# A change to a kernel

A Trainium2 kernel in Tile for eight cores. Each change is traced through the code before it is run; then its result is given, and at the end why.

## The inputs

From the reference program:

~~~python
D_MODEL = 2048
BATCH = 1
SEQ = 256
DEPTH = 1
GRID_W = 64
CTX_LEN = 256
DA_HEADS = 8
DA_HEAD_DIM = 64
DA_V = 2 * DA_HEAD_DIM
MLA_HEADS = 8
MLA_Q_RANK = 512
MLA_KV_RANK = 256
MLA_NOPE = 128
MLA_ROPE = 64
MLA_V = 128
MLA_SCALE = (MLA_NOPE + MLA_ROPE) ** -0.5
ROPE_DIM = 64
ROPE_THETA = 10000.0
FFN_HIDDEN = -(-8 * D_MODEL // (3 * 256)) * 256
Q_BLOCK = 128
EPS = 1e-6
DA_Q_W = DA_HEADS * 2 * DA_HEAD_DIM
DA_K_W = DA_HEADS * 2 * DA_HEAD_DIM
DA_V_W = DA_HEADS * DA_V
_IN_SIZES = (DA_Q_W, DA_K_W, DA_V_W, MLA_Q_RANK, MLA_KV_RANK, MLA_ROPE, D_MODEL, D_MODEL)
_IN_SPLITS = tuple(sum(_IN_SIZES[:i + 1]) for i in range(len(_IN_SIZES) - 1))
IN_W = sum(_IN_SIZES)
kernel_name = "hybrid_diffattn_mla_gated_dit_block"
_drawn_inputs = setup_float32
def setup_float32(seed: int = 0) -> dict:
    key = jax.random.key(0)
    ks = jax.random.split(key, 22)
    f32 = jnp.float32
    def w(k, shape, fan_in):
        return jax.random.normal(k, shape, f32) * fan_in ** -0.5
    def gain(k, shape):
        return 1.0 + 0.02 * jax.random.normal(k, shape, f32)
    return {
        "x": jax.random.normal(ks[0], (BATCH, SEQ, D_MODEL), f32),
        "c": jax.random.normal(ks[1], (BATCH, D_MODEL), f32),
        "ctx": jax.random.normal(ks[2], (BATCH, CTX_LEN, D_MODEL), f32),
        "c_ctx": jax.random.normal(ks[3], (D_MODEL,), f32),
        "w_ada": w(ks[4], (DEPTH, D_MODEL, 6 * D_MODEL), D_MODEL),
        "b_ada": 0.01 * jax.random.normal(ks[5], (DEPTH, 6 * D_MODEL), f32),
        "norm1_g": gain(ks[6], (DEPTH, D_MODEL)),
        "norm2_g": gain(ks[7], (DEPTH, D_MODEL)),
        "w_in": w(ks[8], (DEPTH, D_MODEL, IN_W), D_MODEL),
        "da_lambda": 0.1 * jax.random.normal(ks[9], (DEPTH, 4, DA_HEAD_DIM), f32),
        "da_subln_g": gain(ks[10], (DEPTH, DA_V)),
        "mla_q_norm_g": gain(ks[11], (DEPTH, MLA_Q_RANK)),
        "mla_kv_norm_g": gain(ks[12], (DEPTH, MLA_KV_RANK)),
        "w_uq": w(ks[13], (DEPTH, MLA_Q_RANK, MLA_HEADS * (MLA_NOPE + MLA_ROPE)), MLA_Q_RANK),
        "w_ukv": w(ks[14], (DEPTH, MLA_KV_RANK, MLA_HEADS * (MLA_NOPE + MLA_V)), MLA_KV_RANK),
        "w_o_da": w(ks[15], (DEPTH, DA_HEADS * DA_V, D_MODEL), DA_HEADS * DA_V),
        "w_o_mla": w(ks[16], (DEPTH, MLA_HEADS * MLA_V, D_MODEL), MLA_HEADS * MLA_V),
        "w_out": w(ks[17], (DEPTH, D_MODEL, D_MODEL), D_MODEL),
        "w_ffn_gate": w(ks[18], (DEPTH, D_MODEL, FFN_HIDDEN), D_MODEL),
        "w_ffn_up": w(ks[19], (DEPTH, D_MODEL, FFN_HIDDEN), D_MODEL),
        "w_ffn_down": w(ks[20], (DEPTH, FFN_HIDDEN, D_MODEL), FFN_HIDDEN),
        "final_norm_g": gain(ks[21], (D_MODEL,)),
    }
def setup_float32(seed=0):
    import zlib
    import numpy as np
    out = dict(_drawn_inputs(seed))
    spreads = {}
    factors = {'b_ada': 3.789,
     'norm1_g': 8.0,
     'norm2_g': 3.873,
     'da_lambda': 8.0,
     'da_subln_g': 24.118,
     'mla_q_norm_g': 8.0,
     'mla_kv_norm_g': 8.0,
     'final_norm_g': 7.496}
    for name, (base, spread) in spreads.items():
        noise = np.random.default_rng([zlib.crc32(name.encode()), seed]).standard_normal(out[name].shape)
        drawn = base * np.exp(spread * noise) if base else spread * noise
        out[name] = __import__('jax').numpy.asarray(drawn.astype(out[name].dtype))
    for name, factor in factors.items():
        out[name] = (out[name] * factor).astype(out[name].dtype)
    return out
def setup_inputs():
    return {k: jnp.asarray(v).astype(jnp.bfloat16) for k, v in setup_float32(0).items()}
~~~

## The kernel

This version passes the check below.

~~~python
import contextlib
import numpy as np
import concourse.bass as bass
from concourse import mybir
BF = mybir.dt.bfloat16
F16 = mybir.dt.float16
F32 = mybir.dt.float32
AF = mybir.ActivationFunctionType
ALU = mybir.AluOpType
AX = mybir.AxisListType
EPS = 1e-6
MLA_SCALE = (128 + 64) ** -0.5
DA_SCALE = 64 ** -0.5
CORES = ("core_a", "core_b", "hbm")
GROUPS = [list(range(8))]
def input_shard_spec():
    return {
        "x": (None, None, CORES),
        "ctx": (None, None, CORES),
        "w_uq": (None, None, CORES),
        "w_ukv": (None, None, CORES),
        "w_o_da": (None, None, CORES),
        "w_o_mla": (None, None, CORES),
        "w_out": (None, None, CORES),
        "w_ffn_gate": (None, None, CORES),
        "w_ffn_up": (None, None, CORES),
        "w_ffn_down": (None, CORES, None),
        "norm1_g": (None, CORES),
        "norm2_g": (None, CORES),
        "final_norm_g": (CORES,),
    }
def _tables():
    t = np.arange(256)
    inv = 10000.0 ** (-np.arange(16, dtype=np.float32) / 16)
    row = (t // 64).astype(np.float32)
    col = (t % 64).astype(np.float32)
    cos = np.zeros((64, 256), np.float32)
    sin = np.zeros((64, 256), np.float32)
    for d in range(64):
        pos = row if d < 32 else col
        cos[d] = np.cos(pos * inv[d % 16])
        sin[d] = np.sin(pos * inv[d % 16])
    return cos, sin
def kernel(tc, ins, outs):
    nc = tc.nc
    out = outs[0]
    V, S, G, T = nc.vector, nc.scalar, nc.gpsimd, nc.tensor
    SP = nc.sync
    cos_np, sin_np = _tables()
    d_id = nc.inline_tensor(np.eye(128, dtype=np.float16), name="c_id")
    d_cst = nc.inline_tensor(np.concatenate([cos_np, sin_np], axis=1).astype(np.float16), name="c_cst")
    SYNC = mybir.DependencyInfo(mybir.DependencyClass.Sync, mybir.DependencyReason.DATA)
    chain = []
    def gated(inst, gate):
        if gate is not None:
            tc.add_manual_dep(inst.ins, gate.ins.name, SYNC, reason="an exchange goes first")
        return inst
    def bulk(inst, gate=None):
        gated(inst, gate)
        if len(chain) >= 3:
            tc.add_manual_dep(inst.ins, chain[-3].ins.name, SYNC, reason="keep the DMA queues short for the exchanges")
        chain.append(inst)
        return inst
    with contextlib.ExitStack() as es:
        P = es.enter_context(tc.sbuf_pool(name="P", bufs=1))
        W2 = es.enter_context(tc.sbuf_pool(name="W2", bufs=2))
        PS = es.enter_context(tc.psum_pool(name="PS", bufs=8))
        Ep = es.enter_context(tc.sbuf_pool(name="E", bufs=1))
        ET = mybir.EngineType
        es.enter_context(tc.manual_schedule(engines={ET.SP, ET.PE, ET.Activation, ET.DVE, ET.Pool}))
        def ps(shape, dt=F32):
            return PS.tile(shape, dt, tag="ps", name="ps")
        class Exchange:
            def __init__(self, dsts):
                self.dsts, self.i, self.incs = dsts, 0, []
                self.cc = es.enter_context(contextlib.ExitStack())
                self.h = self.cc.enter_context(tc.collective(replica_groups=GROUPS, shared_outs=dsts, sems=len(dsts)))
            def send(self, src, **pat):
                n_ = len(self.incs)
                pat = pat or dict(repeat="R p f -> S p R f")
                self.incs.append(self.h.remote_dma_broadcast_einops(self.dsts[n_], src, remote_sem=self.h.sems[n_], **pat))
            def wait(self, n=None):
                end = len(self.incs) if n is None else self.i + n
                while self.i < end:
                    self.h.wait_inc(self.h.sems[self.i], self.incs[self.i], acquire=[self.dsts[self.i]])
                    self.i += 1
            def close(self):
                self.wait()
                self.cc.close()
        pid_sp = SP.partition_id()
        xo = P.tile([128, 4, 256], BF, name="xo")
        for i, n_ in ((2, "x"), (0, "ctx")):
            S.dma_start(out=xo[:, i:i + 2, :], in_=ins[n_][0].rearrange("(t p) c -> p t c", p=128))
        id16 = P.tile([128, 128], F16, name="id16")
        S.dma_start(out=id16[:], in_=d_id[:, :])
        stgc = P.tile([32, 128], BF, name="stgc")
        G.dma_start(out=stgc[0:16, :], in_=ins["c"][0, :].rearrange("(k p) -> k p", p=128))
        G.dma_start(out=stgc[16:32, :], in_=ins["c_ctx"][:].rearrange("(k p) -> k p", p=128))
        stgb = P.tile([14, 128], BF, name="stgb")
        S.dma_start(out=stgb[12:14, :], in_=ins["norm1_g"][0, :].rearrange("(b p) -> b p", p=128))
        ssa = P.tile([128, 8, 4], F32, name="ssa")
        hT = Ep.tile([128, 2, 2, 8, 256], F16, name="hT", offset=86528)
        lata = Ep.tile([128, 2, 8, 256], F16, name="lata", offset=102912)
        omla = P.tile([128, 8, 256], BF, name="omla")
        odaa = P.tile([128, 8, 256], BF, name="odaa")
        ma = Ep.tile([128, 2, 8, 256], BF, name="ma", offset=57344)
        ua = P.tile([128, 2, 8, 257], BF, name="ua")
        sta2 = P.tile([128, 8, 2], F32, name="sta2")
        xa = Exchange([ssa[:]] + [hT[:, i // 2, i % 2] for i in range(4)] + [lata[:, 1], lata[:, 0], omla[:], odaa[:], ma[:, 0], ma[:, 1], ua[:, 0], ua[:, 1], sta2[:]])
        stg = P.tile([9, 128], BF, name="stg")
        lam1 = P.tile([1, 4, 64], BF, name="lam1")
        mhalf = P.tile([128, 4], F32, name="mhalf")
        V.memset(mhalf[:], -0.5)
        onesb = P.tile([128, 1], BF, name="onesb")
        V.memset(onesb[:], 1.0)
        ones16 = P.tile([128, 128], BF, name="ones16")
        V.memset(ones16[:], 1.0)
        wd5 = Ep.tile([128, 2048], BF, name="wd5", offset=65536)
        V.memset(wd5[64:128, :], 0.0)
        hh = P.tile([128, 6, 256], BF, name="hh")
        V.memset(hh[64:128, 5, :], 0.0)
        for dst, src in (
            (lam1[:], ins["da_lambda"][0:1, :, :]),
            (stg[0:2, :], ins["norm2_g"][0, :].rearrange("(b p) -> b p", p=128)),
            (stg[2:3, :], ins["da_subln_g"][0:1, :]),
            (stg[3:7, :], ins["mla_q_norm_g"][0, :].rearrange("(s p) -> s p", p=128)),
            (stg[7:9, :], ins["mla_kv_norm_g"][0, :].rearrange("(s p) -> s p", p=128)),
        ):
            G.dma_start(out=dst, in_=src)
        w_ada, w_in = ins["w_ada"], ins["w_in"]
        def ada_load(j, off, gates=(None, None)):
            t = Ep.tile([128, 16, 256], BF, name=f"ada{j}", offset=off)
            for h in range(2):
                bulk(SP.dma_start(
                    out=t[:, 8 * h:8 * h + 8, :],
                    in_=w_ada[0, 1024 * h:1024 * h + 1024, bass.ds(pid_sp * 256 + j * 2048, 256)].rearrange("(k p) c -> p k c", p=128),
                ), gates[h])
            return t
        def win_load(name, c0, stride, n, off, gate=None, halves=None):
            t = Ep.tile([128, 16, n], BF, name=name, offset=off)
            halves = halves or (2 if n > 128 else 1)
            for h in range(halves):
                r = 2048 // halves
                bulk(SP.dma_start(
                    out=t[:, 16 // halves * h:16 // halves * (h + 1), :],
                    in_=w_in[0, r * h:r * (h + 1), bass.ds(pid_sp * stride + c0, n)].rearrange("(k p) c -> p k c", p=128),
                ), gate if h == 0 else None)
            return t
        ada = {}
        ada[1] = ada_load(1, 0)
        SP.dma_start(
            out=stgb[0:12, :],
            in_=ins["b_ada"][0, :].rearrange("(j c) -> j c", j=6)[:, bass.ds(pid_sp * 256, 256)].rearrange("j (b p) -> j b p", p=128),
        )
        def to_columns(rows, n, name):
            pv = ps([128, n], BF)
            T.transpose(pv[:], rows[:], ident[0:n, 0:n])
            v = P.tile([128, n], F32, name=name)
            V.tensor_copy(v[:], pv[:])
            return v
        ident = P.tile([128, 128], BF, name="ident")
        V.tensor_copy(ident[:], id16[:])
        ssx = P.tile([128, 4], F32, name="ssx")
        def own_stats(i):
            junk = W2.tile([128, 256], BF, name="junk")
            return V.scalar_tensor_tensor(junk[:], xo[:, i, :], 1.0, xo[:, i, :], op0=ALU.mult, op1=ALU.mult, accum_out=ssx[:, i:i + 1])
        def warm(n):
            p = ps([128, 256])
            for _ in range(n):
                T.matmul(p[:], ident[:], xo[:, 0, :], start=True, stop=True)
        for i in (2, 3, 0, 1):
            stats_done = own_stats(i)
        vecc = to_columns(stgc, 32, "vecc")
        cth = P.tile([128, 32], F32, name="cth")
        S.activation(cth[:], vecc[:], AF.Tanh, scale=0.5)
        xa.send(ssx[:])
        xa.wait()
        ada[0] = ada_load(0, 8192, (None, stats_done))
        wlat = win_load("wlat", 3072, 128, 128, 40960)
        csil = P.tile([128, 16, 2], F16, name="csil")
        cs2 = P.tile([128, 32], F32, name="cs2")
        V.scalar_tensor_tensor(cs2[:], cth[:], 1.0, vecc[:], op0=ALU.add, op1=ALU.mult)
        V.tensor_scalar(csil[:].rearrange("p k s -> p s k"), cs2[:].rearrange("p (s k) -> p s k", s=2), 0.5, None, op0=ALU.mult)
        csf = P.tile([128, 16], F32, name="csf")
        V.tensor_scalar(csf[:], cs2[:, 0:16], 0.5, None, op0=ALU.mult)
        def ada_mv(j, n, ks=range(16), pp=None):
            pp = pp or [ps([128, 2]) for _ in range(2)]
            for b in range(2):
                for k in ks:
                    T.matmul(pp[b][:, 0:n], ada[j][:, k, b * 128:(b + 1) * 128], csil[:, k, 0:n], start=(k == 0), stop=(k == 15))
            return pp
        msx = P.tile([128, 4], F32, name="msx")
        V.tensor_reduce(msx[:], ssa[:].rearrange("p r t -> p t r"), axis=AX.X, op=ALU.add)
        V.tensor_scalar(msx[:], msx[:], 1.0 / 2048, EPS, op0=ALU.mult, op1=ALU.add)
        rsx = P.tile([128, 4], F32, name="rsx")
        G.tensor_tensor(rsx[:], msx[:], mhalf[:], op=ALU.pow)
        vecb = to_columns(stgb, 14, "vecb")
        bada, g1n = vecb[:, 0:12].rearrange("p (j b) -> p j b", j=6), vecb[:, 12:14]
        modm = P.tile([128, 2, 2, 2], F32, name="modm")
        bt = P.tile([128, 2], F32, name="bt")
        V.tensor_scalar(bt[:], bada[:, 1, :], 1.0, None, op0=ALU.add)
        pp = ada_mv(1, 2)
        dgx = P.tile([128, 4, 128], F16, name="dgx")
        for i in (2, 3, 0, 1):
            V.tensor_scalar(dgx[:, i, :], id16[:], rsx[:, i:i + 1], None, op0=ALU.mult)
        for b in range(2):
            V.tensor_scalar(modm[:, :, 0, b], pp[b][:, 0:2], bt[:, b:b + 1], g1n[:, b:b + 1], op0=ALU.add, op1=ALU.mult)
        pp = ada_mv(0, 2, range(8))
        pt = [ps([128, 512]) for _ in range(2)]
        for i in (2, 3, 0, 1):
            for b in range(2):
                T.matmul(pt[b][:, i * 128:(i + 1) * 128], xo[:, i, b * 128:(b + 1) * 128], dgx[:, i, :], start=True, stop=True)
        ada_mv(0, 2, range(8, 16), pp)
        for b in range(2):
            V.tensor_scalar(modm[:, :, 1, b], pp[b][:, 0:2], bada[:, 0, b:b + 1], None, op0=ALU.add)
        hb = Ep.tile([128, 2, 2, 256], F16, name="hb", offset=113664)
        for st in range(2):
            src = [pt[b][:, (1 - st) * 256:(1 - st) * 256 + 256] for b in range(2)]
            V.tensor_scalar(hb[:, st, 0, :], src[0], modm[:, st, 0, 0:1], modm[:, st, 1, 0:1], op0=ALU.mult, op1=ALU.add)
            hb_done = S.activation(hb[:, st, 1, :], src[1], AF.Identity, bias=modm[:, st, 1, 1:2], scale=modm[:, st, 0, 1:2])
        for i in range(4):
            xa.send(hb[:, i // 2, i % 2, :])
        xa.wait()
        wk = win_load("wk", 1024, 128, 128, 45056, hb_done, 2)
        wuqr = Ep.tile([128, 4, 192], BF, name="wuqr", offset=125440)
        bulk(SP.dma_start(out=wuqr[:], in_=ins["w_uq"][0].rearrange("(s p) c -> p s c", p=128)))
        wukvr = Ep.tile([128, 2, 256], BF, name="wukvr", offset=127488)
        SP.dma_start(out=wukvr[:], in_=ins["w_ukv"][0].rearrange("(s p) c -> p s c", p=128))
        vecg = to_columns(stg, 9, "vecg")
        g2n, gda, gql, gkl = vecg[:, 0:2], vecg[:, 2:3], vecg[:, 3:7], vecg[:, 7:9]
        gda8 = P.tile([128, 1], F32, name="gda8")
        V.tensor_scalar(gda8[:], gda, 0.8, None, op0=ALU.mult)
        lprod = P.tile([1, 2, 64], F32, name="lprod")
        lr = lam1[:].rearrange("p (a b) d -> p a b d", b=2)
        V.tensor_tensor(lprod[:], lr[:, :, 0, :], lr[:, :, 1, :], op=ALU.mult)
        lsum = P.tile([1, 2], F32, name="lsum")
        V.tensor_reduce(lsum[:], lprod[:], axis=AX.X, op=ALU.add)
        lexp = P.tile([1, 2], F32, name="lexp")
        S.activation(lexp[:], lsum[:], AF.Exp)
        nl1 = P.tile([1, 1], F32, name="nl1")
        V.scalar_tensor_tensor(nl1[:], lexp[:, 1:2], -0.2, lexp[:, 0:1], op0=ALU.add, op1=ALU.subtract)
        one1 = P.tile([1, 128], F32, name="one1")
        V.memset(one1[:], 1.0)
        warm(18)
        pl = ps([128, 1])
        T.matmul(pl[:], one1[:], nl1[:], start=True, stop=True)
        nlam = P.tile([128, 1], F32, name="nlam")
        V.tensor_copy(nlam[:], pl[:])
        def proj(w, c0, m, st):
            p = ps([128, 256])
            for b in range(2):
                for R in range(8):
                    T.matmul(p[0:m, :], w[:, 2 * R + b, c0:c0 + m], hT[:, st, b, R, :], start=(b == 0 and R == 0), stop=(b == 1 and R == 7))
            return p
        lat = Ep.tile([128, 2, 256], F16, name="lat", offset=117760)
        kT = Ep.tile([128, 512], F16, name="kT", offset=118784)
        qT = Ep.tile([128, 256], F16, name="qT", offset=122880)
        vda = Ep.tile([128, 4, 128], BF, name="vda", offset=119808)
        p = proj(wlat, 0, 128, 0)
        S.copy(lat[:, 1, :], p[:])
        p = proj(wlat, 0, 128, 1)
        lat_done = V.tensor_copy(lat[:, 0, :], p[:])
        xa.send(lat[:, 1, :])
        xa.send(lat[:, 0, :])
        xa.wait()
        cstt = P.tile([128, 512], F16, name="cstt")
        bulk(SP.dma_start(out=cstt[0:64, :], in_=d_cst[:, :]), lat_done)
        cosT, sinT = cstt[:, 0:256], cstt[:, 256:512]
        rot = P.tile([128, 128], F16, name="rot")
        rotv, idv = (t[:].rearrange("p (g h s) -> p g h s", h=2, s=16) for t in (rot, id16))
        V.tensor_scalar(rotv[:, :, 0, :], idv[:, :, 1, :], -1.0, None, op0=ALU.mult)
        V.tensor_copy(rotv[:, :, 1, :], idv[:, :, 0, :])
        wuq = P.tile([128, 4, 192], F16, name="wuq")
        wukv = P.tile([128, 2, 256], F16, name="wukv")
        wv = win_load("wv", 2048, 128, 128, 49152, None, 2)
        wq = win_load("wq", 0, 128, 128, 53248, None, 2)
        wga = win_load("wga", 3904, 256, 256, 69632)
        wgb = win_load("wgb", 3904 + 2048, 256, 256, 77824)
        womla = P.tile([128, 8, 256], BF, name="womla")
        bulk(SP.dma_start(out=womla[:], in_=ins["w_o_mla"][0, :, :].rearrange("(k p) c -> p k c", p=128)))
        woda = P.tile([128, 8, 256], BF, name="woda")
        bulk(SP.dma_start(out=woda[:], in_=ins["w_o_da"][0, :, :].rearrange("(k p) c -> p k c", p=128)))
        wout = P.tile([128, 16, 256], BF, name="wout")
        for h in range(2):
            bulk(SP.dma_start(out=wout[:, 8 * h:8 * h + 8, :], in_=ins["w_out"][0, 1024 * h:1024 * h + 1024, :].rearrange("(k p) c -> p k c", p=128)))
        ada[2] = ada_load(2, 0)
        def rope_raw(psrc, m):
            raw = W2.tile([128, 256], F16, name="rraw", bufs=3)
            S.copy(raw[0:m, :], psrc)
            return raw
        def rope_rot(raw, m):
            pr = ps([128, 256])
            T.matmul(pr[0:m, :], rot[0:m, 0:m], raw[0:m, :], start=True, stop=True)
            return pr[0:m, :]
        def rope_mix(dst, pa, pr, m):
            t1 = W2.tile([128, 256], F32, name="rt1")
            t2 = W2.tile([128, 256], F32, name="rt2")
            V.tensor_tensor(t1[0:m, :], pa, cosT[0:m, :], op=ALU.mult)
            V.tensor_tensor(t2[0:m, :], pr, sinT[0:m, :], op=ALU.mult)
            V.tensor_tensor(dst, t1[0:m, :], t2[0:m, :], op=ALU.add)
        latx = lata[:, 1]
        for i in range(4):
            V.tensor_scalar(wuq[:, i, :], wuqr[:, i, :], gql[:, i:i + 1], None, op0=ALU.mult)
        pkx, pkc = ps([128, 256]), ps([128, 256])
        for h in range(2):
            for st, p in ((0, pkx), (1, pkc)):
                for k in range(8 * h, 8 * h + 8):
                    T.matmul(p[:], wk[:, k, :], hT[:, st, k % 2, k // 2, :], start=(k == 0), stop=(k == 15))
        rawk = rope_raw(pkx[:], 128)
        S.copy(kT[:, 0:256], pkc[:])
        for i in range(2):
            S.activation(wukv[:, i, :], wukvr[:, i, :], AF.Copy, scale=gkl[:, i:i + 1])
        skv = Ep.tile([128, 2, 2, 256], BF, name="sqkv", offset=113664)
        V.tensor_tensor(skv[:], lata[:, :, 4:6, :], lata[:, :, 4:6, :], op=ALU.mult)
        pqr = ps([64, 256])
        for i in range(4):
            T.matmul(pqr[:], wuq[:, i, 128:192], latx[:, i, :], start=(i == 0), stop=(i == 3))
        rawq = rope_raw(pqr[:], 64)
        pqn = ps([128, 256])
        for i in range(4):
            T.matmul(pqn[:], wuq[:, i, 0:128], latx[:, i, :], start=(i == 0), stop=(i == 3))
        qn = Ep.tile([128, 256], F16, name="qn", offset=123392)
        S.copy(qn[:], pqn[:])
        S.copy(cstt[64:128, :], cstt[0:64, :])
        pkvs = []
        for t in range(4):
            if t % 2 == 0:
                pk2 = ps([128, 2, 256])
            for i in range(2):
                T.matmul(pk2[:, t % 2, :], lata[:, t // 2, 4 + i, (t % 2) * 128:(t % 2) * 128 + 128], wukv[:, i, :],
                         start=(t % 2 == 0 and i == 0), stop=(t % 2 == 1 and i == 1))
            pkvs.append(pk2[:, t % 2, :])
        pst = ps([128, 4])
        for t in range(4):
            for i in range(2):
                T.matmul(pst[:, t:t + 1], skv[:, t // 2, i, (t % 2) * 128:(t % 2) * 128 + 128], onesb[:], start=(i == 0), stop=(i == 1))
        msl = P.tile([128, 6], F32, name="msl")
        rl = P.tile([128, 6], F32, name="rl")
        V.tensor_scalar(msl[:, 2:6], pst[:], 1.0 / 256, EPS, op0=ALU.mult, op1=ALU.add)
        G.tensor_tensor(rl[:, 2:6], msl[:, 2:6], mhalf[:, 0:4], op=ALU.pow)
        kr = Ep.tile([64, 512], F16, name="kr", offset=124416)
        V.tensor_copy(kr[:, 0:256], lata[0:64, 0, 6, :])
        prkr = rope_rot(latx[:, 6, :], 64)
        rope_mix(kr[:, 256:512], latx[0:64, 6, :], prkr, 64)
        vml = Ep.tile([128, 4, 128], BF, name="vml", offset=120832)
        kn = Ep.tile([128, 512], F16, name="kn", offset=121856)
        ktks = []
        for t in range(4):
            ktk = W2.tile([128, 128], F16, name="ktk", bufs=4)
            V.tensor_scalar(ktk[:], pkvs[t][:, 0:128], rl[:, 2 + t:3 + t], None, op0=ALU.mult)
            ktks.append(ktk)
            v = (t + 2) % 4
            S.activation(vml[:, v, :], pkvs[v][:, 128:256], AF.Copy, scale=rl[:, 2 + v:3 + v])
        pr = rope_rot(rawq, 64)
        qr = Ep.tile([64, 256], F16, name="qr", offset=123904)
        rope_mix(qr[:], rawq[0:64, :], pr, 64)
        prk = rope_rot(rawk, 128)
        sq = Ep.tile([128, 4, 256], BF, name="sqq", offset=111104)
        S.activation(sq[:], latx[:, 0:4, :], AF.Square)
        def smax_exp(psc, scale):
            mx = W2.tile([128, 1], F32, name="mx", bufs=6)
            V.tensor_reduce(mx[:], psc[:], axis=AX.X, op=ALU.max)
            nb = W2.tile([128, 1], F32, name="nb", bufs=6)
            V.tensor_scalar(nb[:], mx[:], scale, -1.0, op0=ALU.mult, op1=ALU.mult)
            pe = W2.tile([128, 512], BF, name="pe", bufs=6)
            sm = W2.tile([128, 1], F32, name="sm", bufs=6)
            S.activation(pe[:], psc[:], AF.Exp, bias=nb[:], scale=scale, accum_out=sm[:])
            return pe, sm
        def smax_diag(sm, extra):
            r = W2.tile([128, 1], F32, name="rr", bufs=6)
            V.reciprocal(r[:], sm[:])
            dg = W2.tile([128, 128], BF, name="dg", bufs=6)
            if extra is None:
                V.tensor_scalar(dg[:], ident[:], r[:], None, op0=ALU.mult)
            else:
                V.tensor_scalar(dg[:], ident[:], r[:], extra[:], op0=ALU.mult, op1=ALU.mult)
            return dg
        def transpose_probs(parts, name, off, both_act=False):
            aT = Ep.tile([128, 4, 256], BF, name=name, offset=off)
            for h in range(2):
                pa = ps([128, 2, 256])
                for kk in range(2):
                    kt = 2 * h + kk
                    for t in range(2):
                        for i, (pe, dg) in enumerate(parts[t]):
                            T.matmul(pa[:, kk, t * 128:(t + 1) * 128], pe[:, kt * 128:(kt + 1) * 128], dg[:],
                                     start=(i == 0), stop=(i == len(parts[t]) - 1))
                if h == 0 and not both_act:
                    V.tensor_copy(aT[:, 0:2, :], pa[:])
                else:
                    S.copy(aT[:, 2 * h:2 * h + 2, :], pa[:])
            return aT
        tg = P.tile([128, 4, 256], BF, name="tg")
        gps = {}
        def gate(i, w, c, k0, k1):
            if k0 == 0:
                gps[i] = ps([128, 256])
            for k in range(k0, k1):
                T.matmul(gps[i][:], w[:, k, c * 128:(c + 1) * 128], hT[:, 0, k % 2, k // 2, :], start=(k == 0), stop=(k == 15))
            if k1 == 16:
                S.activation(tg[:, i, :], gps[i][:], AF.Tanh, scale=0.5)
        pvs = ps([128, 4, 128])
        def vproj(h, i):
            for k in range(8 * h, 8 * h + 8):
                T.matmul(pvs[:, i, :], hT[:, 1 - i // 2, k % 2, k // 2, (i % 2) * 128:(i % 2) * 128 + 128], wv[:, k, :],
                         start=(i == 0 and k == 0), stop=(i == 3 and k == 15))
            if h == 1 and i == 3:
                S.copy(vda[:], pvs[:])
        for i in range(4):
            vproj(0, i)
        ptk = ps([128, 512], F16)
        for t in range(4):
            T.transpose(ptk[:, t * 128:(t + 1) * 128], ktks[t][:], id16[:])
        V.tensor_copy(kn[:], ptk[:])
        rope_mix(kT[:, 256:512], rawk[:], prk, 128)
        vproj(1, 0)
        vproj(1, 1)
        pst = ps([128, 2])
        for t in range(2):
            for i in range(4):
                T.matmul(pst[:, t:t + 1], sq[:, i, t * 128:(t + 1) * 128], onesb[:], start=(i == 0), stop=(i == 3))
        V.tensor_scalar(msl[:, 0:2], pst[:], 1.0 / 512, EPS, op0=ALU.mult, op1=ALU.add)
        G.tensor_tensor(rl[:, 0:2], msl[:, 0:2], mhalf[:, 0:2], op=ALU.pow)
        rq = P.tile([128, 2], F32, name="rq")
        V.tensor_scalar(rq[:], rl[:, 0:2], MLA_SCALE, None, op0=ALU.mult)
        vproj(1, 2)
        vproj(1, 3)
        psm = []
        for t in range(2):
            psc = ps([128, 512])
            T.matmul(psc[:], qn[:, t * 128:(t + 1) * 128], kn[:], start=True, stop=False)
            T.matmul(psc[:], qr[:, t * 128:(t + 1) * 128], kr[:], start=False, stop=True)
            psm.append(psc)
        em = [smax_exp(psm[t], rq[:, t:t + 1]) for t in range(2)]
        pq = ps([128, 256])
        for k in range(16):
            T.matmul(pq[:], wq[:, k, :], hT[:, 0, k % 2, k // 2, :], start=(k == 0), stop=(k == 15))
        raw = rope_raw(pq[:], 128)
        gate(0, wga, 0, 0, 4)
        dm = [smax_diag(em[t][1], None) for t in range(2)]
        pr = rope_rot(raw, 128)
        rope_mix(qT[:], raw[:], pr, 128)
        aTm = transpose_probs([[(em[t][0], dm[t])] for t in range(2)], "aTm", 127488, True)
        def da_scores(t):
            r = []
            for s in range(2):
                psc = ps([128, 512])
                T.matmul(psc[:], qT[64 * s:64 * s + 64, t * 128:(t + 1) * 128], kT[64 * s:64 * s + 64, :], start=True, stop=True)
                r.append(psc)
            return r
        gate(0, wga, 0, 4, 8)
        ed = [smax_exp(p, DA_SCALE) for t in range(2) for p in da_scores(t)]
        gate(0, wga, 0, 8, 16)
        po = ps([128, 256])
        for kt in range(4):
            T.matmul(po[:], vml[:, kt, :], aTm[:, kt, :], start=(kt == 0), stop=(kt == 3))
        oml = P.tile([128, 256], BF, name="oml")
        S.copy(oml[:], po[:])
        xa.send(oml[:])
        dd = [smax_diag(ed[i][1], nlam if i % 2 else None) for i in range(4)]
        gate(1, wga, 1, 0, 16)
        gate(2, wgb, 0, 0, 8)
        aT = transpose_probs([[(ed[2 * t][0], dd[2 * t]), (ed[2 * t + 1][0], dd[2 * t + 1])] for t in range(2)], "aTd", 125440)
        gate(2, wgb, 0, 8, 13)
        msd = P.tile([128, 2], F32, name="msd")
        pos = []
        for t in range(2):
            po = ps([128, 128])
            for kt in range(4):
                T.matmul(po[:], aT[:, kt, t * 128:(t + 1) * 128], vda[:, kt, :], start=(kt == 0), stop=(kt == 3))
            junk = W2.tile([128, 128], BF, name="junk2")
            S.activation(junk[:], po[:], AF.Square, accum_out=msd[:, t:t + 1])
            pos.append(po)
        V.tensor_scalar(msd[:], msd[:], 1.0 / 128, EPS, op0=ALU.mult, op1=ALU.add)
        rsd = P.tile([128, 2], F32, name="rsd")
        G.tensor_tensor(rsd[:], msd[:], mhalf[:, 0:2], op=ALU.pow)
        xa.wait()
        ons = []
        for t in range(2):
            on = W2.tile([128, 128], BF, name="on")
            V.tensor_scalar(on[:], pos[t][:], rsd[:, t:t + 1], None, op0=ALU.mult)
            ons.append(on)
        gate(2, wgb, 0, 13, 16)
        gate(3, wgb, 1, 0, 10)
        pt = ps([128, 256], BF)
        for t in range(2):
            T.transpose(pt[:, t * 128:(t + 1) * 128], ons[t][:], ident[:])
        oda = P.tile([128, 256], BF, name="oda")
        oda_done = V.tensor_scalar(oda[:], pt[:], gda8[:], None, op0=ALU.mult)
        xa.send(oda[:])
        ada[4] = ada_load(4, 8192, (oda_done, None))
        gate(3, wgb, 1, 10, 16)
        pt = ps([128, 2, 256], BF)
        for b in range(2):
            for t in range(2):
                T.transpose(pt[:, b, t * 128:(t + 1) * 128], xo[:, 2 + t, b * 128:(b + 1) * 128], ident[:])
        xoT = P.tile([128, 2, 256], BF, name="xoT")
        V.tensor_copy(xoT[:], pt[:])
        m2 = Ep.tile([128, 2, 256], F32, name="m2", offset=118784)
        pbs = {}
        def merge_b(b, k0, k1):
            if k0 == 0:
                pbs[b] = ps([128, 256])
            for k in range(k0, k1):
                T.matmul(pbs[b][:], womla[:, k, b * 128:(b + 1) * 128], omla[:, k, :], start=(k == 0), stop=(k == 7))
            if k1 == 8:
                V.scalar_tensor_tensor(m2[:, b, :], tg[:, 2 + b, :], 1.0, pbs[b][:], op0=ALU.add, op1=ALU.mult)
        merge_b(0, 0, 8)
        merge_b(1, 0, 4)
        m1 = Ep.tile([128, 2, 256], F32, name="m1", offset=115712)
        xa.wait()
        wgu0 = Ep.tile([128, 16, 512], BF, name="wgu0", offset=28672)
        wgu1 = Ep.tile([128, 16, 896], BF, name="wgu1", offset=0)
        def ffn_load(tl, c0, n_, up, gate=None, hs=(0, 1)):
            w = ins["w_ffn_up"] if up else ins["w_ffn_gate"]
            for h in hs:
                bulk(SP.dma_start(
                    out=tl[:, 8 * h:8 * h + 8, up * n_:(up + 1) * n_],
                    in_=w[0, 1024 * h:1024 * h + 1024, c0:c0 + n_].rearrange("(k p) c -> p k c", p=128),
                ), gate if h == hs[0] else None)
        m = P.tile([128, 2, 256], BF, name="m")
        for b in range(2):
            if b == 1:
                merge_b(1, 4, 8)
            pa = ps([128, 256])
            for k in range(8):
                T.matmul(pa[:], woda[:, k, b * 128:(b + 1) * 128], odaa[:, k, :], start=(k == 0), stop=(k == 7))
            V.scalar_tensor_tensor(m1[:, b, :], tg[:, b, :], 1.0, pa[:], op0=ALU.add, op1=ALU.mult)
            m_done = V.tensor_tensor(m[:, b, :], m1[:, b, :], m2[:, b, :], op=ALU.add)
            xa.send(m[:, b, :])
        xa.wait()
        ada[3] = ada_load(3, 16384, (m_done, None))
        ffn_load(wgu0, 0, 256, 0)
        g1h = P.tile([128, 2], F32, name="g1h")
        A2 = P.tile([128, 2], F32, name="A2")
        u = P.tile([128, 2, 257], BF, name="u")
        pp = ada_mv(2, 1)
        for b in range(2):
            V.tensor_scalar(g1h[:, b:b + 1], pp[b][:, 0:1], bada[:, 2, b:b + 1], 0.5, op0=ALU.add, op1=ALU.mult)
        x1 = Ep.tile([128, 2, 256], F32, name="x1", offset=123904)
        sx = Ep.tile([128, 2, 256], BF, name="sx", offset=125952)
        pp = ada_mv(4, 1)
        for b in range(2):
            V.tensor_scalar(A2[:, b:b + 1], pp[b][:, 0:1], bada[:, 4, b:b + 1], 1.0, op0=ALU.add, op1=ALU.add)
        V.tensor_tensor(A2[:], A2[:], g2n, op=ALU.mult)
        gA = P.tile([128, 2], F32, name="gA")
        V.tensor_tensor(gA[:], A2[:], g1h[:], op=ALU.mult)
        xoA = Ep.tile([128, 2, 256], F32, name="xoA", offset=121856)
        for b in range(2):
            V.tensor_scalar(xoA[:, b, :], xoT[:, b, :], A2[:, b:b + 1], None, op0=ALU.mult)
        warm(3)
        pws = [ps([128, 256]) for _ in range(2)]
        def w_out(b):
            for o in range(2):
                for R in range(8):
                    T.matmul(pws[o][:], wout[:, 2 * R + b, o * 128:(o + 1) * 128], ma[:, b, R, :], start=(b == 0 and R == 0), stop=(b == 1 and R == 7))
        w_out(0)
        w_out(1)
        for o in range(2):
            V.scalar_tensor_tensor(u[:, o, 0:256], pws[o][:], gA[:, o:o + 1], xoA[:, o, :], op0=ALU.mult, op1=ALU.add)
        pp = ada_mv(3, 1)
        for o in range(2):
            V.tensor_scalar(u[:, o, 256:257], pp[o][:, 0:1], bada[:, 3, o:o + 1], None, op0=ALU.add)
            xa.send(u[:, o, :])
        for o in range(2):
            V.scalar_tensor_tensor(x1[:, o, :], pws[o][:], g1h[:, o:o + 1], xoT[:, o, :], op0=ALU.mult, op1=ALU.add)
            S.activation(sx[:, o, :], x1[:, o, :], AF.Square)
        def row_sums(sqt, name):
            pst = ps([128, 2])
            for t in range(2):
                for b in range(2):
                    T.matmul(pst[:, t:t + 1], sqt[:, b, t * 128:(t + 1) * 128], onesb[:], start=(b == 0), stop=(b == 1))
            dst = P.tile([128, 2], F32, name=name)
            return dst, V.tensor_copy(dst[:], pst[:])
        def row_rstd(sta, name):
            sr = P.tile([128, 2], F32, name=name + "r")
            V.tensor_reduce(sr[:], sta[:].rearrange("p r t -> p t r"), axis=AX.X, op=ALU.add)
            V.tensor_scalar(sr[:], sr[:], 1.0 / 2048, EPS, op0=ALU.mult, op1=ALU.add)
            rr = P.tile([128, 2], F32, name=name + "rr")
            G.tensor_tensor(rr[:], sr[:], mhalf[:, 0:2], op=ALU.pow)
            return rr
        warm(8)
        st2, st2_done = row_sums(sx, "st2")
        xa.send(st2[:])
        warm(11)
        ffn_load(wgu0, 0, 256, 1, st2_done)
        ffn_load(wgu1, 256, 448, 0, None, (0,))
        xa.wait(1)
        x1h = Ep.tile([128, 2, 256], BF, name="x1h", offset=121856)
        V.tensor_copy(x1h[:], x1[:])
        wg5 = Ep.tile([128, 16, 128], BF, name="wg5", offset=111360)
        def ffn_half(p, i, up, h, by_block=False):
            for n_ in range(8):
                k = 2 * n_ + h if by_block else 8 * h + n_
                if i < 2:
                    w = wgu0[:, k, up * 256 + i * 128:up * 256 + i * 128 + 128]
                elif i < 5:
                    c = up * 448 + (i - 2) * 128
                    w = wgu1[:, k, c:c + 128]
                else:
                    w = wg5[:, k, :]
                T.matmul(p[:], w, ua[:, k % 2, k // 2, :], start=(h == 0 and n_ == 0), stop=(h == 1 and n_ == 7))
        rb = Ep.tile([128, 256], F32, name="rb", offset=126976)
        def ffn_evac(i, pg, pu):
            bg = W2.tile([128, 2], F32, name="bg")
            zg = W2.tile([128, 256], F32, name="zg")
            sg = W2.tile([128, 256], F32, name="sg")
            zu = W2.tile([128, 256], F32, name="zu")
            V.tensor_copy(bg[:, 0:1], pg[:, 256:257])
            V.tensor_tensor(zg[:], pg[:, 0:256], rb[:], op=ALU.mult)
            if i < 5:
                S.activation(sg[:], zg[:], AF.Silu, bias=bg[:, 0:1])
                V.tensor_copy(bg[:, 1:2], pu[:, 256:257])
                V.tensor_tensor(zu[:], pu[:, 0:256], rb[:], op=ALU.mult)
                V.scalar_tensor_tensor(hh[:, i, :], zu[:], bg[:, 1:2], sg[:], op0=ALU.add, op1=ALU.mult)
            else:
                S.activation(sg[64:128, :], zg[0:64, :], AF.Silu, bias=bg[0:64, 0:1])
                V.scalar_tensor_tensor(hh[0:64, 5, :], zg[64:128, :], bg[64:128, 0:1], sg[64:128, :], op0=ALU.add, op1=ALU.mult)
        acc = {(i, up): ps([128, 257]) for i in range(2) for up in range(2)}
        for b in range(2):
            for i in range(2):
                ffn_half(acc[i, 0], i, 0, b, True)
            if b == 0:
                xa.wait(1)
        ffn_load(wgu1, 256, 448, 0, None, (1,))
        ffn_load(wgu1, 256, 448, 1)
        wd = Ep.tile([128, 5, 2048], BF, name="wd", offset=45056)
        wdown = ins["w_ffn_down"]
        ada[5] = Ep.tile([128, 16, 256], BF, name="ada5", offset=86528)
        for h in range(2):
            cols = slice(1024 * h, 1024 * h + 1024)
            for k0, k1 in ((0, 3), (3, 5)):
                bulk(SP.dma_start(out=wd[:, k0:k1, cols], in_=wdown[0, 128 * k0:128 * k1, cols].rearrange("(k p) c -> p k c", p=128)))
            bulk(SP.dma_start(out=wd5[0:64, cols], in_=wdown[0, 640:704, cols]))
            bulk(SP.dma_start(
                out=ada[5][:, 8 * h:8 * h + 8, :],
                in_=w_ada[0, 1024 * h:1024 * h + 1024, bass.ds(pid_sp * 256 + 5 * 2048, 256)].rearrange("(k p) c -> p k c", p=128),
            ))
        gfr = P.tile([128, 256], BF, name="gfr")
        SP.dma_start(out=gfr[:], in_=ins["final_norm_g"][:].rearrange("(o c) -> o c", o=1).broadcast_to([128, 256]))
        xa.close()
        r2 = row_rstd(sta2, "n2")
        dgh = W2.tile([128, 2, 128], BF, name="dgh", bufs=1)
        dgl = W2.tile([128, 2, 128], BF, name="dgl", bufs=1)
        for t in range(2):
            V.tensor_scalar(dgh[:, t, :], ident[:], r2[:, t:t + 1], None, op0=ALU.mult)
            V.scalar_tensor_tensor(dgl[:, t, :], ident[:], r2[:, t:t + 1], dgh[:, t, :], op0=ALU.mult, op1=ALU.subtract)
        for h in range(2):
            for i in range(2):
                ffn_half(acc[i, 1], i, 1, h)
        prb = ps([128, 256])
        for t in range(2):
            for i, dg in enumerate((dgh, dgl)):
                T.matmul(prb[:, t * 128:(t + 1) * 128], ones16[:], dg[:, t, :], start=(i == 0), stop=(i == 1))
        V.tensor_copy(rb[:], prb[:])
        ffn_evac(0, acc[0, 0], acc[0, 1])
        ffn_evac(1, acc[1, 0], acc[1, 1])
        mids = [[ps([128, 257]) for _ in range(2)] for _ in range(3)]
        for up in range(2):
            for h in range(2):
                for i in range(2, 5):
                    ffn_half(mids[i - 2][up], i, up, h)
                    if up == 1 and h == 1:
                        if i == 2:
                            V.tensor_copy(wg5[:, :, 0:64], wgu1[:, :, 384:448])
                            V.tensor_copy(wg5[:, :, 64:128], wgu1[:, :, 832:896])
                        ffn_evac(i, mids[i - 2][0], mids[i - 2][1])
        p = ps([128, 257])
        for b in range(2):
            ffn_half(p, 5, 0, b)
        ffn_evac(5, p, p)
        PIECES = ((0, 128), (128, 64), (192, 64))
        dra, ya, sta, ygs, osb, dps = [], [], [], [], [], []
        for i, (lo, n) in enumerate(PIECES):
            dra.append(Ep.tile([128, 8, 2 * n], BF, name=f"dra{i}", offset=94720 + 32 * lo))
            dps.append(Ep.tile([128, 8, 2 * n], BF, name=f"dp{i}", offset=69632 + 32 * lo))
            ya.append(Ep.tile([n, 8, 256], BF, name=f"ya{i}", offset=4096 * i))
            osb.append(Ep.tile([n, 2048], BF, name=f"osb{i}", offset=12288 + 4096 * i))
            ygs.append(P.tile([n, 256], BF, name=f"yg{i}"))
            sta.append(P.tile([n, 8, 2], F32, name=f"sta3{i}"))
        rstd = [None] * len(PIECES)
        xc = Exchange([dra[0][:], dra[1][:], sta[0][:], ya[0][:], dra[2][:], sta[1][:], ya[1][:], sta[2][:], ya[2][:]])
        g2v = P.tile([128, 2], F32, name="g2v")
        dg2 = P.tile([128, 2, 128], F16, name="dg2")
        def down(i, g0, g1):
            lo, n = PIECES[i]
            per = 512 // n
            ng = 16 // per
            dflat = dps[i][:].rearrange("p s f -> p (s f)")
            for g in range(g0, g1):
                if i == 0 and g == 0:
                    pds = [ps([128, 512]) for _ in range(2)]
                    for ks in (range(5), (5,)):
                        for o in range(8):
                            for k in ks:
                                w = wd[:, k, o * 128:(o + 1) * 128] if k < 5 else wd5[:, o * 128:(o + 1) * 128]
                                T.matmul(pds[o // 4][:, (o % 4) * 128:(o % 4 + 1) * 128], w, hh[:, k, lo:lo + n],
                                         start=(k == 0 and o % 4 == 0), stop=(k == 5 and o % 4 == 3))
                    S.copy(dflat[:, 0:512], pds[0][:])
                    S.copy(dflat[:, 512:1024], pds[1][:])
                    continue
                if i == 0 and g == 1:
                    continue
                halves = 2 if g == ng - 1 else 1
                pd = [ps([128, 512 // halves]) for _ in range(halves)]
                for q in range(per):
                    dst = pd[q * halves // per][:, (q % (per // halves)) * n:(q % (per // halves) + 1) * n]
                    o = g * per + q
                    for k in range(6):
                        w = wd[:, k, o * 128:(o + 1) * 128] if k < 5 else wd5[:, o * 128:(o + 1) * 128]
                        T.matmul(dst, w, hh[:, k, lo:lo + n], start=(k == 0), stop=(k == 5))
                if g < ng - 1:
                    S.copy(dflat[:, g * 512:(g + 1) * 512], pd[0][:])
                else:
                    S.copy(dflat[:, g * 512:g * 512 + 256], pd[0][:])
                    (V.tensor_copy if i == 2 else S.copy)(dflat[:, g * 512 + 256:(g + 1) * 512], pd[1][:])
            if g1 == ng:
                xc.send(dps[i][:], rearrange="R p S f -> S p R f")
        def total_res(i):
            lo, n = PIECES[i]
            pq = [ps([n, 128]) for _ in range(2)]
            for b in range(2):
                T.matmul(pq[b][:], x1h[:, b, lo:lo + n], ident[:], start=True, stop=False)
            return pq
        def total(i, pq):
            lo, n = PIECES[i]
            st = P.tile([n, 2], F32, name=f"st3{i}")
            for b in range(2):
                for R in range(8):
                    T.matmul(pq[b][:], dra[i][:, R, b * n:(b + 1) * n], dg2[:, b, :], start=False, stop=(R == 7))
                junk = W2.tile([128, 256], BF, name="junk")
                S.activation(junk[0:n, 0:128], pq[b][:], AF.Square, accum_out=st[:, b:b + 1])
                V.tensor_tensor(ygs[i][:, b * 128:(b + 1) * 128], pq[b][:], gfr[0:n, b * 128:(b + 1) * 128], op=ALU.mult)
            xc.send(st[:])
            xc.send(ygs[i][:])
        def scale(i):
            n = PIECES[i][1]
            sr = P.tile([n, 1], F32, name=f"sr3{i}")
            V.tensor_reduce(sr[:], sta[i][:].rearrange("p r t -> p (r t)"), axis=AX.X, op=ALU.add)
            V.tensor_scalar(sr[:], sr[:], 1.0 / 2048, EPS, op0=ALU.mult, op1=ALU.add)
            rr = P.tile([n, 1], F32, name=f"rr3{i}")
            G.tensor_tensor(rr[:], sr[:], mhalf[0:n, 0:1], op=ALU.pow)
            rstd[i] = rr
        def store(i):
            lo, n = PIECES[i]
            yflat = ya[i][:].rearrange("p r c -> p (r c)")
            V.tensor_scalar(osb[i][:, 0:1600], yflat[:, 0:1600], rstd[i][:], None, op0=ALU.mult)
            S.activation(osb[i][:, 1600:2048], yflat[:, 1600:2048], AF.Copy, scale=rstd[i][:])
            SP.dma_start(out=out[0, lo:lo + n, :], in_=osb[i][:])
        sum5 = [Ep.tile([128, 256], F16, name=f"sum5{j}", offset=24576 + 512 * j) for j in range(2)]
        acc5 = [Ep.tile([128, 256], F32, name=f"acc5{j}", offset=25600 + 1024 * j) for j in range(2)]
        for k in range(16):
            j = k % 2
            dst = sum5[j] if k >= 14 else acc5[j]
            if k < 2:
                V.tensor_scalar(dst[:], ada[5][:, k, :], csf[:, k:k + 1], None, op0=ALU.mult)
            else:
                V.scalar_tensor_tensor(dst[:], ada[5][:, k, :], csf[:, k:k + 1], acc5[j][:], op0=ALU.mult, op1=ALU.add)
        down(0, 0, 4)
        down(1, 0, 2)
        pp = [ps([128, 1]) for _ in range(2)]
        for b in range(2):
            for j in range(2):
                T.matmul(pp[b][:], sum5[j][:, b * 128:(b + 1) * 128], onesb[:], start=(j == 0), stop=(j == 1))
        for b in range(2):
            V.tensor_scalar(g2v[:, b:b + 1], pp[b][:, 0:1], bada[:, 5, b:b + 1], None, op0=ALU.add)
        for b in range(2):
            V.tensor_scalar(dg2[:, b, :], id16[:], g2v[:, b:b + 1], None, op0=ALU.mult)
        down(2, 0, 1)
        xc.wait(1)
        total(0, total_res(0))
        down(2, 1, 2)
        xc.wait(1)
        total(1, total_res(1))
        pq = total_res(2)
        xc.wait(1)
        scale(0)
        xc.wait(1)
        store(0)
        xc.wait(1)
        total(2, pq)
        xc.wait(1)
        scale(1)
        xc.wait(2)
        scale(2)
        store(1)
        xc.close()
        store(2)
~~~

## The check

Each version is built for the chip and then run in the instruction-level simulator with its race detector on. The run must end, and the outputs must be finite and agree with the reference within bounds. A version can fail by a data race, a semaphore race, a deadlock, NaN or inf, wrong values, a read of memory that it has not written, or a refusal by the build. The simulator fills memory that was never written with NaN and refuses most reads of bytes that still belong to an earlier tile. Tile gives a tile its slot at its first write; tiles of one tag take their slots in the order in which the code first writes them, while other ready work may be reordered; a deadlock over slots is found when the kernel is built. The race detector takes semaphore waits and drains, with what follows from them, as order. Queue order serves between TensorE's matmuls and transposes, except in the row-tile case below; on another engine it does not order a compute instruction's write after an earlier compute instruction's read, whatever the distance. It also counts as data races, when nothing orders them, two engines on one PSUM bank and 32-partition quadrant, reads included; two matmuls from different row tiles of one tiling mode into one bank and quadrant; and two Pool instructions in which different Q7 cores both read or both write the same 16 partitions, the cores being counted from each operand's start partition. A wait on an engine's compute instruction covers its earlier compute instructions. Most reads of SBUF or PSUM bytes last written under another tensor's name are refused, padding included.

## Change 1, to the kernel above

~~~diff
--- before.py
+++ after.py
@@ -757,7 +757,7 @@
             else:
                 V.scalar_tensor_tensor(dst[:], ada[5][:, k, :], csf[:, k:k + 1], acc5[j][:], op0=ALU.mult, op1=ALU.add)
         down(0, 0, 4)
-        down(1, 0, 2)
+        down(1, 0, 1)
         pp = [ps([128, 1]) for _ in range(2)]
         for b in range(2):
             for j in range(2):
@@ -766,23 +766,25 @@
             V.tensor_scalar(g2v[:, b:b + 1], pp[b][:, 0:1], bada[:, 5, b:b + 1], None, op0=ALU.add)
         for b in range(2):
             V.tensor_scalar(dg2[:, b, :], id16[:], g2v[:, b:b + 1], None, op0=ALU.mult)
-        down(2, 0, 1)
+        down(1, 1, 2)
         xc.wait(1)
         total(0, total_res(0))
+        down(2, 0, 1)
+        xc.wait(2)
+        scale(0)
+        xc.wait(1)
         down(2, 1, 2)
+        store(0)
         xc.wait(1)
         total(1, total_res(1))
         pq = total_res(2)
         xc.wait(1)
-        scale(0)
         xc.wait(1)
-        store(0)
-        xc.wait(1)
+        scale(1)
         total(2, pq)
         xc.wait(1)
-        scale(1)
-        xc.wait(2)
+        store(1)
+        xc.wait(1)
         scale(2)
-        store(1)
         xc.close()
         store(2)
~~~

### Trace

1. Hunks in order.
 - `down(1, 0, 2)` becomes `down(1, 0, 1)`: `dps[1]`, one `ps` tile before `pp`.
 - `down(1, 1, 2)` now follows the `dg2` writes: two `ps` tiles and the send of `dps[1]`.
 - `down(2, 0, 1)` moves after `total(0, ...)`.
 - `xc.wait(2)`, `scale(0)`, `xc.wait(1)` come before `down(2, 1, 2)`, and `store(0)` after it.
 - `total(1)` and `pq = total_res(2)` follow one more wait.
 - `scale(1)` precedes `total(2, pq)`; `store(1)` precedes `scale(2)`; the waits are regrouped.

2. Does each send still meet its destination? `send` takes `self.dsts[n_]` with `n_ = len(self.incs)`, over the list dra0, dra1, sta0, ya0, dra2, sta1, ya1, sta2, ya2. `down(0,0,4)` has ng = 4 and sends index 0. `down(1,0,1)` has n = 64, per = 8, ng = 2, so `g1 == ng` is false and nothing goes. `down(1,1,2)` sends index 1. `total(0)` sends 2 and 3. `down(2,0,1)` sends none, `down(2,1,2)` sends 4, `total(1)` sends 5 and 6, `total(2)` sends 7 and 8. The pairing matches in all nine places.

3. Waits run by hand, `self.i` starting at 0. `wait(1)` takes dra0, then `total(0)`. `wait(2)` takes dra1 and sta0, then `scale(0)`. `wait(1)` takes ya0; `store(0)` follows. The next takes dra2, then `total(1)`, whose dra1 was acquired earlier. Two single waits take sta1 and ya1; `scale(1)` and `total(2)` follow, with dra2 in hand. Then sta2, `store(1)`, ya2, `scale(2)`, `close` with nothing left, `store(2)`. Every `incs[self.i]` exists when indexed (at the wait for 4 the length is 5; for 8 it is 9). No buffer is read before its acquire.

4. Does a removed wait leave a reader bare? The old sequence acquired nine entries, and the new one acquires nine, each on its own semaphore `self.h.sems[self.i]`. No two increments share one, so no wait can be met by another exchange.

5. Is `dps[1]` complete at its send? g = 0 writes columns 0 to 511 by `S.copy(dflat[:, g * 512:(g + 1) * 512], ...)`; g = 1 writes 512 to 767 and 768 to 1023. The buffer holds 8 × 128 = 1024 columns. `dps[2]` is likewise filled by its two calls, the last 256 columns by DVE. Both sends come after the final part in code and carry Tile's data dependencies.

6. PSUM slots, tag `ps`, 8 bufs. First writes from the change on: d1g0 (0), pp (1, 2), d1g1 (3, 4), residual 0 (5, 6), d2g0 (7), d2g1 (8, 9), residual 1 (10, 11), residual 2 (12, 13). With 8 slots, if they come free in that order, tile 8 reuses the slot of 0, tile 10 that of 2, tile 12 that of 4, tile 13 that of 5. The readers of 5 are the Square and the multiply in `total(0)`, before `total_res(2)` in both queues. All earlier tiles have readers placed before the reuse, so no slot cycle forms.

7. Engine queues as a deadlock question. PE: pp waits for `sum5`, whose DVE chain over `ada[5]` needs none of the moved work. d1g1 then waits behind pp, which delays the dra1 send only. DVE: `total(0)` multiplies, `scale(0)` reductions, d2g1 copy, `store(0)`. The Pool `pow` of `scale(0)` needs those reductions, and dra1, sta0 and ya0 are all sent before their waits. No core waits for a peer's send that the peer places behind the same wait: the dra2 wait follows the dra2 send, sta1 and ya1 follow `total(1)`.

8. Can the accumulation in `pq` be broken? `total_res` uses `start=True, stop=False`, and `total` continues with `start=False` on the same tiles. The Trainium skill's PSUM page states that `first_mm` clears bits over one bank and the written quadrants; the two `pq` tiles occupy separate banks, and between `total_res(2)` and `total(2, pq)` no other `ps` tile is first written. The bits survive.

9. Addresses: dps0 spans 69632–73727, dps1 73728–75775, dps2 75776–77823; ya ends at 12288, osb at 24576, sum5 and acc5 lie in 24576–27647. These live ranges are disjoint, so the new overlap of `store(0)` with `down(2)` or `store(1)` with `total(2)` shares no bytes. `rstd[i]` is set by each `scale(i)` before `store(i)`.

10. Bank conflicts: d2g1 is evacuated by ACT and DVE from two separate `pd` tiles. In `total`, Square and multiply read one tile, and Tile orders two engines within a tensor.

11. Weighing: no fault was met. The riskiest access is `total(2, pq)` reading `dra[2]` with its wait far above; the single wait before `total(1, total_res(1))` takes index 4 and closes it. A pass is expected.

Verdict before the run: it passes the check (chance of passing: 92 in 100).

### Result

The version passed the check.

## Why change 1 passed

A near version failed with a data race:

~~~text
concourse.bass_interp.WorkerRaceCondition: Worker process crashed during simulation: 2 (exit code 1), 3 (exit code 1), 4 (exit code 1), 5 (exit code 1), 6 (exit code 1), 7 (exit code 1), 8 (exit code 1)
Worker 2 raised bass_rust.RaceCondition: Multi-core race on sta30_1426: prior op issued by core 1, current op issued by core 1 (detected on core 1)
READ(sta30_1426) without proper synchronization with prior op WRITE(sta30_1426) that updates collective_2_88 to 18, but this READ only waited on collective_2_88 >= 16.
[cut]
~~~

From that version to this one:

~~~diff
--- before.py
+++ after.py
@@ -771,5 +771,5 @@
         total(0, total_res(0))
         down(2, 0, 1)
-        xc.wait(1)
+        xc.wait(2)
         scale(0)
         xc.wait(1)
@@ -780,10 +780,11 @@
         pq = total_res(2)
         xc.wait(1)
+        xc.wait(1)
+        scale(1)
         total(2, pq)
         xc.wait(1)
-        scale(1)
-        xc.wait(2)
+        store(1)
+        xc.wait(1)
         scale(2)
-        store(1)
         xc.close()
         store(2)
~~~

The easiest place to break is `scale(0)`, now placed early. It reads `sta[0]`, third entry of `xc`'s list, so three entries must be acquired first. `xc.wait(1)` before `total(0, total_res(0))` takes `dra[0]`; `xc.wait(2)` takes `dra[1]` and `sta[0]`. The next `xc.wait(1)` takes `ya[0]` ahead of `store(0)`, and one more takes `dra[2]`.

The rule, settled from the tools' source: as called here, `wait_inc` itself holds no engine; it makes later accesses to the buffers in `acquire=` wait for the count. A wait placed near a reader therefore does nothing for it unless the running index has passed that reader's buffer.

The near version had `xc.wait(1)` there, taking only `dra[1]`. `scale(0)` then read `sta[0]` unacquired, matching the message: READ of `sta30` against a write that updates the semaphore to 18, having waited only for 16. Each sender's push adds 2, so 18 is likely the first new push above a count left by earlier use of that semaphore. By the same count `store(0)` there ran with `ya[0]` unacquired; the message does not show it (not run).

The second hunk's regrouping keeps later readers covered: `sta[1]` before `scale(1)`, `ya[1]` before `store(1)`, `sta[2]` before `scale(2)`.

On a chip. No chip run of this version is shown, and a pass in the simulator leaves that open.

The trace in hindsight. The forecast was right. Step 3 decided it: its index-by-index list recounts correctly, with `wait(2)` taking `dra[1]` and `sta[0]`, the exact line whose shorter form raced. Step 4's "No two increments share one" holds only between the nine entries, whose semaphores are distinct; within one entry all eight senders add 2 each to the same semaphore, 16 in all. Step 11 names `total(2, pq)` as riskiest, while the near version broke at `scale(0)`; its closing count for `dra[2]` is correct. Step 6's list of first writes, step 5's columns and step 9's byte ranges recount correctly. Step 6's "in both queues" is wrong in its wording: `total_res(2)` issues only TensorE matmuls, in neither reader's queue, so the reuse of that slot rests on its release after the readers, which come earlier in the code. The result settles, for the check, the doubts about slot cycles and send order in steps 6 and 7.

To carry over. When reads of exchanged buffers are moved among waits that advance one running index, run that index by hand and check that it has passed each reader's own buffer, since here a wait protects, of these reads, only those of the buffer it acquires.
